# A change to a kernel

A Trainium2 kernel in raw Bass. Each change is traced through the code before it is run; then its result is given, and at the end why.

## The inputs

From the reference program:

~~~python
D_MODEL = 1024
BATCH = 1
SEQ = 512
DEPTH = 1
Q_BLOCK = 128
EPS = 1e-6
MLA_HEADS = 8
MLA_Q_LORA = 384
MLA_KV_LORA = 256
MLA_NOPE = 128
MLA_ROPE = 64
MLA_V = 128
ROPE_BASE = 10000.0
DSA_HEADS = 8
DSA_HEAD_DIM = 128
IDX_HEADS = 8
IDX_DIM = 64
DSA_TOPK_MAX = 256
NSA_HEADS = 8
NSA_GROUPS = 2
NSA_HEAD_DIM = 128
CMP_STRIDE = 16
CMP_LEN = 2 * CMP_STRIDE
CMP_HIDDEN = 256
SEL_BLOCK = 64
SEL_COUNT = 16
WINDOW = 512
REL_BUCKETS = 32
REL_MAX_DIST = 128
REL_HEADS = DSA_HEADS + NSA_HEADS
MEM_LEN = 256
CROSS_HEADS = 4
CROSS_HEAD_DIM = D_MODEL // CROSS_HEADS
D_FF = 4 * D_MODEL
N_BRANCH = 3
BRANCH_WIDTH = D_MODEL
NORM_PRE_MIX, NORM_POST_MIX, NORM_PRE_CROSS, NORM_MEM, NORM_POST_CROSS, NORM_PRE_MLP, NORM_POST_MLP = 0, 1, 2, 3, 4, 5, 6
N_NORMS = 7
D_IN = sum(IN_WIDTHS)
kernel_name = 'hybrid_mla_dsa_nsa_gated_block'
_drawn_inputs = setup_inputs
def setup_inputs(seed: int = 0) -> dict:
    key = jax.random.key(seed)
    ks = jax.random.split(key, 20)
    f32 = jnp.float32
    def nrm(k, shape):
        return jax.random.normal(k, shape, f32)
    def w(k, shape, fan_in):
        return nrm(k, shape) * fan_in ** -0.5
    dk = NSA_HEAD_DIM
    return {
        'x': nrm(ks[0], (BATCH, SEQ, D_MODEL)),
        'mem': nrm(ks[1], (BATCH, MEM_LEN, D_MODEL)),
        'positions': jnp.tile(jnp.arange(SEQ, dtype=jnp.int32)[None, :], (BATCH, 1)),
        'rel_bias': 0.5 * nrm(ks[2], (REL_BUCKETS, REL_HEADS)),
        'norm_gains': 1.0 + 0.05 * nrm(ks[3], (DEPTH, N_NORMS, D_MODEL)),
        'w_in': w(ks[4], (DEPTH, D_MODEL, D_IN), D_MODEL),
        'mla_q_norm': 1.0 + 0.05 * nrm(ks[5], (DEPTH, MLA_Q_LORA)),
        'mla_kv_norm': 1.0 + 0.05 * nrm(ks[6], (DEPTH, MLA_KV_LORA)),
        'mla_w_uq': w(ks[7], (DEPTH, MLA_Q_LORA, MLA_HEADS * (MLA_NOPE + MLA_ROPE)), MLA_Q_LORA),
        'mla_w_ukv': w(ks[8], (DEPTH, MLA_KV_LORA, MLA_HEADS * (MLA_NOPE + MLA_V)), MLA_KV_LORA),
        'nsa_cmp_pos': 0.5 * nrm(ks[9], (DEPTH, 2, CMP_LEN, dk)),
        'nsa_cmp_w1': w(ks[10], (DEPTH, 2, CMP_LEN * dk, CMP_HIDDEN), CMP_LEN * dk),
        'nsa_cmp_w2': w(ks[11], (DEPTH, 2, CMP_HIDDEN, dk), CMP_HIDDEN),
        'w_branch': w(ks[12], (DEPTH, N_BRANCH, BRANCH_WIDTH, D_MODEL), BRANCH_WIDTH),
        'w_out': w(ks[13], (DEPTH, D_MODEL, D_MODEL), D_MODEL),
        'cross_wq': w(ks[14], (DEPTH, D_MODEL, D_MODEL), D_MODEL),
        'cross_wkv': w(ks[15], (DEPTH, D_MODEL, 2 * D_MODEL), D_MODEL),
        'cross_wo': w(ks[16], (DEPTH, D_MODEL, D_MODEL), D_MODEL),
        'mlp_w1': w(ks[17], (DEPTH, D_MODEL, D_FF), D_MODEL),
        'mlp_w2': w(ks[18], (DEPTH, D_FF, D_MODEL), D_FF),
    }
def setup_inputs(seed=0):
    import zlib
    import numpy as np
    out = dict(_drawn_inputs(seed))
    spreads = {}
    factors = {'mla_q_norm': 3.792, 'mla_kv_norm': 2.708}
    for name, (base, spread) in spreads.items():
        noise = np.random.default_rng([zlib.crc32(name.encode()), seed]).standard_normal(out[name].shape)
        drawn = base * np.exp(spread * noise) if base else spread * noise
        out[name] = __import__('jax').numpy.asarray(drawn.astype(out[name].dtype))
    for name, factor in factors.items():
        out[name] = (out[name] * factor).astype(out[name].dtype)
    return out
~~~

## The kernel

This version passes the check below. Parts that the changes do not touch are left out, as marked.

~~~python
from contextlib import ExitStack
import numpy as np
import concourse.bass as bass
import concourse.mybir as mybir
F32 = mybir.dt.float32
F32R = mybir.dt.float32r
I32 = mybir.dt.int32
ALU = mybir.AluOpType
ACT = mybir.ActivationFunctionType
AX = mybir.AxisListType.X
P = 128
T = 512
NT = T // P
D = 1024
KD = D // P
EPS = 1e-6
# ... lines 17 to 19 left out
DQ, DKV, ROPE = 384, 256, 64
# ... lines 21 to 23 left out
MEM = 256
NC = T // 16 - 1
FF = 4 * D
SW = 256
GROUPS = D // SW
# ... lines 29 to 34 left out
def shape_constants():
    n = np.arange(T - 1, -1, -1)
    exact = 16
    far = exact + (np.log(np.maximum(n, 1) / exact) / np.log(128 / exact) * exact).astype(np.int64)
    bucket = np.where(n < exact, n, np.minimum(far, 31))
# ... lines 40 to 46 stand in the diff
    late = (np.arange(NC) * 16 + 31)[None, None, :] > t[:, :, None]
    return {
        "c_ident": np.eye(P, dtype=np.float32),
        "c_onehot": onehot,
        "c_turn": turn,
# ... lines 52 to 54 left out
def layer(nc, a, out):
# ... lines 56 to 58 left out
    def at(name, shape, kb, dt=F32):
        return nc.alloc_sbuf_tensor_at(name, shape, dt, offset=base + int(kb * KB))
    def sem(name):
        return ctx.enter_context(nc.semaphore(name))
    with ctx:
        raw = [at(f"raw{i}", [P, KD, SW], 8 * i) for i in range(2)]
        wh = [at(f"weight_high{i}", [P, KD, SW], 16 + 8 * i, F32R) for i in range(2)]
        wl = [at(f"weight_low{i}", [P, KD, SW], 32 + 8 * i, F32R) for i in range(2)]
        hTH = at("hidden_high", [P, KD, T], 48, F32R)
        hTL = at("hidden_low", [P, KD, T], 64, F32R)
# ... lines 69 to 75 left out
        probsT = at("probsT", [P, 3, T], 160)
        xN = at("x_rows", [P, NT, D], 96)
        latN = at("latent_rows", [P, NT, 704], 80)
# ... lines 79 to 85 stand in the diff
        strip0 = at("causal_strip", [P, T], 150)
        posI = at("positions_int", [P, T], 154, I32)
# ... lines 88 to 94 stand in the diff
        strips = at("bias_strips", [P, 2, 2, T], 170)
        biased = at("selection_strips", [P, 2, UNIT], 178)
        kcT = at("kcT", [P, 2, T], 128)
# ... lines 98 to 119 left out
        XT = at("residual", [P, KD, T], 80)
# ... lines 121 to 135 left out
        ident = at("ident", [P, P], 206)
        small = at("small", [P, 288], 206.5)
        gains = small[:, 0:61]
        posT = small[:, 61:125]
        stat = small[:, 125:133]
        rstat = small[:, 133:141]
# ... lines 142 to 145 left out
        turn = small[:, 205:207]
# ... lines 147 to 152 left out
        eps = small[:, 279:280]
        spare = small[:, 280:281]
        gainRows = at("gain_rows", [64, P], 128)
# ... lines 156 to 162 stand in the diff
        G = [ps("dense0", [P, 2, T]), ps("dense1", [P, 2, T])]
        S = [ps("score0", [P, T]), ps("score1", [P, T])]
        PT = ps("turned", [P, T])
        OT = ps("attended", [P, T])
        SCORE = [S[0], S[1], PT]
        TURNED = [PT, S[0]]
        ATT = [S[1], OT]
        def flat(tile):
            return tile[:, :, :].rearrange("p k c -> p (k c)")
        def wide(tile, k, c):
            return flat(tile)[:, 0:k * c].rearrange("p (k c) -> p k c", c=c)
        win = a["w_in"][0].rearrange("(k p) c -> p k c", p=P)
        def square_slab(w, c0, c1, k0=0):
            return [(w[:, k0:k0 + KD, c0:c1], lambda t: t[:, :, 0:c1 - c0])]
# ... lines 177 to 181 left out
        slabs, slab_at = [], {}
        def slab(name, pieces):
            slab_at[name] = len(slabs)
            slabs.append(pieces)
        slab(("lat", 0), square_slab(win, 0, 256))
        slab(("lat", 1), square_slab(win, 256, 512))
# ... lines 188 to 197 stand in the diff
        def merge_slabs(b):
            for n in range(GROUPS):
                slab(("bg", b, n), square_slab(win, C_BG + b * D + n * SW, C_BG + b * D + (n + 1) * SW))
                slab(("bp", b, n), square_slab(rows("w_branch", b), n * SW, (n + 1) * SW))
# ... lines 202 to 208 left out
        def nsa_slab(name, i):
# ... lines 210 to 213 left out
            else:
                c0, c1 = {"kk": (C_KS, C_KW), "vv": (C_VS, C_VW)}[name]
# ... lines 216 to 248 left out
        halved |= {slab_at[name] for name in (("lat", 0), ("kk", 0), ("vv", 0), ("cq", 0), ("wo", 1),
                                              ("co", 2), ("co", 3))}
        split_at = [s + 1 + sum(h <= s for h in halved) for s in range(SLABS)]
# ... lines 252 to 273 stand in the diff
        def part(s):
            events[0] += 1
            used_at[s] = events[0]
        def product(name, taker, s=None):
            product_at[name] = len(takers)
            takers.append(taker)
            part(s)
            ready_at[name] = events[0]
        product("setup", "V")
        for i in range(4):
# ... lines 284 to 293 stand in the diff
            product(("m1", p), "A", slab_at["uq", p])
            product(("m2", p), "V", slab_at["uq", p])
            product(("m3", p), "A", slab_at["ukv", p])
            product(("m4", p), "A", slab_at["ukv", p])
# ... lines 298 to 333 left out
        for f in range(2):
            for n in range(8):
                product(("up", f, n), "A", slab_at["up", f, n])
            for n in range(GROUPS):
                part(slab_at["down", f, n, 0])
                product(("down", f, n), "A" if f == 0 else "V", slab_at["down", f, n, 1])
        for i in range(4):
            product(("out", i), "A")
        taken_count = [takers[:i + 1].count(t) for i, t in enumerate(takers)]
        UNITS_MLA, UNITS_DSA = 8, 16
        NSA_TILES = 4 * NT + 2
# ... lines 345 to 350 stand in the diff
        loaded = [sem("slab_loaded0"), sem("slab_loaded1")]
        high_ready = sem("slab_high_ready")
        low_ready = sem("slab_low_ready")
        product_ready = sem("product_ready")
        taken = {"A": sem("product_taken_by_act"), "V": sem("product_taken_by_dve")}
# ... lines 356 to 359 left out
        x_scaled = sem("x_rows_scaled")
# ... lines 361 to 363 left out
        hidden_high = sem("hidden_high_ready")
        bias_row_ready = sem("bias_row_ready")
        scratch_written = sem("scratch_written")
        angle_ready = sem("angle_ready")
        sine_ready = sem("sine_ready")
# ... lines 369 to 371 left out
        index_ready = sem("index_scores_ready")
# ... lines 373 to 436 left out
        def out_row(w):
            return w[0].rearrange("(t p) d -> p t d", p=P)
        @block.sync
# ... lines 440 to 446 stand in the diff
            sp.dma_start(posRows[:, :], a["nsa_cmp_pos"][0].rearrange("n l d -> (n l) d")).then_inc(s_setup, 16)
            sp.dma_start(tab[:, :], a["rel_bias"]).then_inc(s_setup, 16)
            sp.dma_start(onehot[:, :], a["c_onehot"]).then_inc(s_setup, 16)
            def load(s):
                if s >= 2:
                    sp.wait_ge(low_ready, split_at[s - 2])
                for src, view in slabs[s]:
                    sp.dma_start(view(raw[s % 2]), src).then_inc(loaded[s % 2], 16)
            for s in range(2):
                load(s)
            sp.dma_start(turn, a["c_turn"]).then_inc(s_pos, 16)
            sp.dma_start(posI[:, :], a["positions"][0].partition_broadcast(P)).then_inc(s_pos, 16)
# ... lines 459 to 472 left out
        def _(pe):
            def free(g):
                if g >= 2:
                    pe.wait_ge(taken[takers[g - 2]], taken_count[g - 2])
# ... lines 477 to 483 left out
            def t_mode(s, dst, cols, chunks, act, wait_chunk=None, k0=0, k_all=None, w0=0):
                high, low = wh[s % 2], wl[s % 2]
                k_all = k_all or chunks
                slab_half(s, 0)
                for k in range(chunks):
                    if s in halved and k == KD // 2:
                        slab_half(s, 1)
                    if wait_chunk:
                        wait_chunk(k)
                    for b, c in enumerate(cols):
# ... lines 494 to 503 stand in the diff
                        mm = blocks3(dst(t), (act[0][:, k0 + k, t * P:(t + 1) * P], act[1][:, k0 + k, t * P:(t + 1) * P]),
                                     (cols(high, k), cols(low, k)), k == 0, k == chunks - 1)
                return mm
            def two(g):
                return [G[g % 2][:, 0, :], G[g % 2][:, 1, :]]
            def pair_cols(c0=0, c1=P):
                return [lambda t, k: t[:, k, c0:c0 + P], lambda t, k: t[:, k, c1:c1 + P]]
            def tokens_out(g):
                v = G[g % 2][:, :, :].rearrange("p b (t c) -> p (b t) c", c=SW)
                return lambda t: v[:, t, :]
            hT = (hTH, hTL)
            both = pair_cols()
# ... lines 516 to 552 stand in the diff
                free(g)
                for b in range(2 if i < 2 else 1):
                    for t in range(NT):
                        c = (2 * i + b) * P
# ... lines 557 to 571 stand in the diff
                if n >= 3:
                    pe.wait_ge(score_taken, n - 2)
                for j, (q, k) in enumerate(terms):
                    mm = pe.matmul(SCORE[n % 3][:, 0:cols], q, k, start=j == 0, stop=j == len(terms) - 1)
                mm.then_inc(score_ready, 1)
            def attend(heads, m):
                def turn_tile(unit, probs_of, i0, rows, m):
# ... lines 579 to 581 left out
                    for i in range(i0, NT):
                        mm = pe.transpose(TURNED[m % 2][0:rows, (i - i0) * P:(i - i0 + 1) * P], probs_of(i), ident[:, :])
                    mm.then_inc(turned_ready, 1)
                def value_tile(att, first, last, value, i0, rows, m):
# ... lines 586 to 588 left out
                    mm = pe.matmul(ATT[att % 2][:, i0 * P:T], value, probsT[0:rows, m % 3, 0:T - i0 * P],
# ... lines 590 to 601 left out
            def causal_parts(unit, slot, value_of):
                def block(j):
                    return lambda i: probs[:, slot, TRI[i] + j * P:TRI[i] + (j + 1) * P]
# ... lines 605 to 611 stand in the diff
            def mla_v(p):
                s = slab_at["ukv", p]
                g = product_at["m4", p]
                free(g)
                v = G[g % 2][:, :, :].rearrange("p b (t h c) -> p (b t) h c", h=2, c=P)
                n_mode(s, lambda t: v[:, t, :, :],
                       lambda t, k: wide(t, 2, 512)[:, k, :].rearrange("p (h c) -> p h c", c=256)[:, :, P:2 * P],
                       2, (latH[:, 3:5, :], latL[:, 3:5, :])).then_inc(product_ready, 1)
            for p in range(4):
                s = slab_at["uq", p]
                g = product_at["m1", p]
                free(g)
                if p == 0:
                    pe.wait_ge(taken["V"], taken_count[product_at["latT", 2]])
# ... lines 626 to 632 stand in the diff
                t_mode(s, two(g), [lambda t, k: wide(t, 2, 512)[:, k, 0:P], lambda t, k: wide(t, 2, 512)[:, k, 256:384]],
                       2, (latH[:, 3:5, :], latL[:, 3:5, :])).then_inc(product_ready, 1)
# ... lines 635 to 638 left out
                pe.wait_ge(taken["V"], taken_count[product_at["m2", p]])
                pe.wait_ge(taken["A"], taken_count[product_at["m3", p]])
# ... lines 641 to 651 stand in the diff
            def merge(b, last_values):
                for n in range(GROUPS):
                    g = product_at["bg", b, n]
                    free(g)
                    t_mode(slab_at["bg", b, n], two(g), both, KD, hT).then_inc(product_ready, 1)
# ... lines 657 to 660 left out
                    t_mode(slab_at["bp", b, n], two(g), both, KD, (oTH, oTL),
                           lambda k: pe.wait_ge(attended_taken, 8 * b + k + 1)).then_inc(product_ready, 1)
# ... lines 663 to 694 left out
            def hidden_rows(kv, c):
# ... lines 696 to 699 left out
                for k in range(KD):
# ... lines 701 to 703 left out
                    mm = blocks3(S[kv][:, 0:SW], (flatH[kv][:, l:l + P], flatL[kv][:, l:l + P]),
                                 (wh[s % 2][:, k, :], wl[s % 2][:, k, :]), c + k == 0, c == 3 and k == KD - 1)
                mm.then_inc(product_ready, 1)
            def turn_hidden():
# ... lines 708 to 710 left out
                for kv in range(2):
                    for k in range(2):
                        col = (2 * kv + k) * 2 * NC
                        mm = pe.transpose(G[g % 2][:, 0, col:col + 2 * NC], hidR[:, kv, k * P:(k + 1) * P],
                                          ident[0:2 * NC, 0:2 * NC])
                mm.then_inc(product_ready, 1)
            def compress():
# ... lines 718 to 723 left out
                for r in range(2):
                    for k in range(2):
                        mm = pe.matmul(G[g % 2][0:NC, 1, r * P:(r + 1) * P], hid[:, 1, k, r * NC:(r + 1) * NC], cmpW2[:, 1, k, :],
# ... lines 727 to 754 left out
            for p in range(4):
# ... lines 756 to 773 left out
                for h in range(2):
                    pe.wait_ge(score_taken, n - 2)
                    for i in range(NT):
                        mm = pe.matmul(SCORE[n % 3][:, i * 32:i * 32 + NC], qT[:, h, i * P:(i + 1) * P],
# ... lines 778 to 802 left out
            def post_squares(j, last_squares):
# ... lines 804 to 808 left out
                for b in range(2):
                    mm = pe.matmul(PT[:, :], ones[:, :], outSquare[j][:, (GROUPS - 1) % 2, b, :], start=False, stop=b == 1)
                mm.then_inc(post_sum[j], 1)
            def out_projection(j, name, act, wait_chunk, begun=0):
                for n in range(GROUPS):
# ... lines 814 to 820 left out
                    k0 = begun if n < 2 else 0
# ... lines 822 to 842 left out
            def cross_values(n):
                pe.wait_ge(cprobs_ready, n + 1)
                pe.wait_ge(cross_taken, (n + 1) * NT)
                for j in range(2):
                    if n:
                        pe.wait_ge(cprobsT_ready, 2 * n)
                    for i in range(NT):
                        mm = pe.transpose((PT, S[0])[j][:, i * P:(i + 1) * P], probX[:, i, j * P:(j + 1) * P], ident[:, :])
# ... lines 851 to 853 left out
                for b in range(2):
                    for j in range(2):
                        pe.wait_ge(cprobsT_ready, 2 * n + j + 1)
                        mm = pe.matmul((OT, S[1])[b][:, :], vxN[:, j, n * SW + b * P:n * SW + (b + 1) * P], probXT[:, j, :],
                                       start=j == 0, stop=j == 1)
                    mm.then_inc(catt_ready, 1)
            for n in range(GROUPS):
# ... lines 861 to 866 left out
                for i in range(NT):
# ... lines 868 to 872 left out
                    for b in range(2):
                        mm = pe.matmul(S[m % 2][:, 0:MEM], qT[:, b, i * P:(i + 1) * P], kxT[:, 2 * n + b, :], start=b == 0, stop=b == 1)
# ... lines 875 to 896 left out
            for i in range(4):
# ... lines 898 to 902 left out
                for c in range(2):
                    for t in range(NT):
                        mm = pe.transpose(v(t)[:, c * P:(c + 1) * P], XT[:, 2 * i + c, t * P:(t + 1) * P], ident[:, :])
                mm.then_inc(product_ready, 1)
        @block.scalar
        def _(act):
            roots = [0]
            def ready(name):
                act.wait_ge(product_ready, ready_at[name])
            def copy(dst, src, scale=1.0):
                return nc.scalar.activation(dst, src, ACT.Copy, scale=scale)
            def high(s):
                if s >= SLABS:
                    return
                act.wait_ge(loaded[s % 2], landed[s])
                if s >= 2:
                    act.wait_ge(product_ready, used_at[s - 2])
                if s in halved:
                    for dst, src in half_pieces(s, wh[s % 2], raw[s % 2]):
                        copy(dst, src).then_inc(high_ready, 1)
                    return
                for dst, src in split_pieces(s, wh[s % 2], raw[s % 2]):
                    ins = copy(dst, src)
                ins.then_inc(high_ready, 1)
            def bank(name):
                return G[product_at[name] % 2]
            def root(tile):
                nc.scalar.activation(tile, tile, ACT.Sqrt).then_inc(root_done, 1)
                roots[0] += 1
            junk = vN[:, :, :].rearrange("p t c -> p (t c)")
# ... lines 933 to 938 stand in the diff
                    act.wait_ge(xsum_ready, t)
                nc.scalar.activation(junk, xN[:, t, :], ACT.Square, accum_out=stat[:, t:t + 1]).then_inc(xsum_ready, 1)
# ... lines 941 to 955 stand in the diff
            for i in range(2):
                ready(("lat", i))
                copy(latN[:, :, i * SW:(i + 1) * SW], bank(("lat", i))[:, :, :].rearrange("p b (t c) -> p (b t) c", c=SW)).then_inc(taken["A"], 1)
                high(i + 2)
            ready(("lat", 2))
            v = bank(("lat", 2))[:, :, :].rearrange("p b (t c) -> p (b t) c", c=SW)
            copy(iw, v[:, :, P:P + 8])
            copy(gateN[:, :, :], v[:, :, P + 8:P + 32])
            copy(latN[:, :, 512:640], v[:, :, 0:P]).then_inc(taken["A"], 1)
            high(slab_at["lat", 2] + 2)
            act.wait_ge(taken["A"], 3)
            for t in range(NT):
                if t:
                    act.wait_ge(latsum_ready, t)
                nc.scalar.activation(junk[:, 0:DQ], latN[:, t, 0:DQ], ACT.Square, accum_out=stat[:, t:t + 1])
                nc.scalar.activation(junk[:, DQ:DQ + DKV], latN[:, t, DQ:DQ + DKV], ACT.Square,
# ... lines 972 to 983 stand in the diff
                    c = 2 * i + b
                    ins = copy(latH[:, c, :], bank(("latT", i))[:, b, :], gains[:, 56 + c:57 + c])
                ins.then_inc(lat_high, 1)
            n = 0
            for i in range(1, NT):
                for h in range(8):
                    act.wait_ge(index_ready, n + 1)
                    if n >= 2:
                        act.wait_ge(index_added, n - 1)
                    nc.scalar.activation(relu[:, n % 2, 0:(i + 1) * P], S[n % 2][:, 0:(i + 1) * P], ACT.Relu).then_inc(index_taken, 1)
# ... lines 994 to 1001 left out
            def turned(heads, m):
                def head_out(att):
                    act.wait_ge(attended_ready, att + 1)
                    copy(oTH[:, att % 8, :], ATT[att % 2][:, :]).then_inc(attended_high, 1)
                waiting = None
                for att, tiles in heads:
                    for n, (rows, cols) in enumerate(tiles):
                        act.wait_ge(turned_ready, m + 1)
                        copy(probsT[0:rows, m % 3, 0:cols], TURNED[m % 2][0:rows, 0:cols]).then_inc(probsT_ready, 1)
                        m += 1
                        if n == 0 and waiting is not None:
                            head_out(waiting)
# ... lines 1014 to 1020 stand in the diff
                copy(qT[:, :, :], bank(("m1", p))[:, :, :]).then_inc(taken["A"], 1)
                ready(("m2", p))
                high(s + 2)
                ready(("m3", p))
                copy(kT[:, :, :], bank(("m3", p))[:, :, :]).then_inc(taken["A"], 1)
# ... lines 1026 to 1031 left out
                copy(vN[:, :, :], bank(("m4", p))[:, :, :].rearrange("p b (t c) -> p (b t) c", c=SW)).then_inc(taken["A"], 1)
# ... lines 1033 to 1247 left out
        def _(dve):
            steps = [0]
            V = nc.vector
            def link(ins):
                steps[0] += 1
                ins.then_inc(dve_step, 1)
                dve.wait_ge(dve_step, steps[0])
            def ready(name):
                dve.wait_ge(product_ready, ready_at[name])
            def bank(name):
                return G[product_at[name] % 2]
            def low(s):
                if s >= SLABS:
                    return
                if s in halved:
                    halves = zip(half_pieces(s, wl[s % 2], raw[s % 2]), half_pieces(s, wh[s % 2], raw[s % 2]))
                    for n, ((dst, src), (hi, _)) in enumerate(halves):
                        dve.wait_ge(high_ready, split_at[s] - 1 + n)
                        V.tensor_tensor(dst, src, hi.bitcast(F32), ALU.subtract).then_inc(low_ready, 1)
                    return
                dve.wait_ge(high_ready, split_at[s])
                pieces = zip(split_pieces(s, wl[s % 2], raw[s % 2]), split_pieces(s, wh[s % 2], raw[s % 2]))
                for (dst, src), (hi, _) in pieces:
                    ins = V.tensor_tensor(dst, src, hi.bitcast(F32), ALU.subtract)
                ins.then_inc(low_ready, 1)
            def rest(dst, src, hi, gain):
                return V.scalar_tensor_tensor(dst, src, gain, hi.bitcast(F32), ALU.mult, ALU.subtract)
# ... lines 1275 to 1304 stand in the diff
            MAGIC = 1.5 * 2.0 ** 23
            C1 = 6.28125
            C2 = 2 * np.pi - C1
            PI = 3.1415925
            for dst, quarter in ((sinT, 0.0), (cosT, 0.25)):
# ... lines 1310 to 1312 left out
                link(V.scalar_tensor_tensor(dst[:, :], turns[:, :], -C1, angle[:, :], ALU.mult, ALU.add))
                link(V.scalar_tensor_tensor(dst[:, :], turns[:, :], -C2, dst[:, :], ALU.mult, ALU.add))
                ins = V.tensor_scalar(dst[:, :], dst[:, :], PI, -PI, ALU.min, ALU.max)
            ins.then_inc(angle_ready, 1)
            def rotate(name, dst):
# ... lines 1318 to 1326 stand in the diff
            root_arg(nstat[:, 0:4], stat[:, 0:4], DQ)
# ... lines 1328 to 1335 stand in the diff
                V.tensor_scalar(latN[:, t, 0:DQ], latN[:, t, 0:DQ], rstat[:, t:t + 1], None, ALU.mult)
                V.tensor_scalar(latN[:, t, DQ:DQ + DKV], latN[:, t, DQ:DQ + DKV], rstat[:, 4 + t:5 + t], None,
                                ALU.mult).then_inc(lat_scaled, 1)
            low(slab_at["iq", 0] + 2)
# ... lines 1340 to 1348 stand in the diff
                    c = 2 * i + b
                    ins = rest(latL[:, c, :], bank(("latT", i))[:, b, :], latH[:, c, :], gains[:, 56 + c:57 + c])
                ins.then_inc(taken["V"], 1)
            dve.wait_ge(s_strip0, 16)
            dve.wait_ge(taken["A"], taken_count[product_at["lat", 2]])
# ... lines 1354 to 1356 left out
            for i in range(1, NT):
                for h in range(8):
# ... lines 1359 to 1362 left out
                    else:
                        dve.wait_ge(index_added, n)
                        ins = V.scalar_tensor_tensor(iscore_of(i), r, iw[:, i, h:h + 1], iscore_of(i), ALU.mult, ALU.add)
# ... lines 1366 to 1380 left out
            def softmax_in(n, slot, bias_of, scale=1.0):
                for i in range(NT):
                    cols = (i + 1) * P
# ... lines 1384 to 1390 left out
            def normalise(u, slot, gate=None):
# ... lines 1392 to 1394 left out
                if gate is not None:
                    link(ins)
                    ins = V.tensor_tensor(r, r, gate, ALU.mult)
# ... lines 1398 to 1418 left out
            def merge(b):
                for n in range(GROUPS):
# ... lines 1421 to 1430 left out
                    if b:
# ... lines 1432 to 1434 left out
                        ins = V.tensor_tensor(gated[:, :, :], bank(("bp", b, n))[:, :, :], sig[:, :, :], ALU.mult)
                    else:
                        ins = V.tensor_tensor(merged[:, 2 * n:2 * n + 2, :], bank(("bp", b, n))[:, :, :], sig[:, :, :], ALU.mult)
# ... lines 1438 to 1471 left out
            for kv, src in enumerate((kcT, vcT)):
# ... lines 1473 to 1476 left out
                for r in range(2):
                    row = src[:, r, :]
                    window = bass.AP(row.tensor, row.offset, [row.ap[0], (1, 32), (16, NC)])
                    ins = V.tensor_tensor(flat_[:, r, :, :], window, posT[:, kv * 32:(kv + 1) * 32].unsqueeze(2).broadcast_to((P, 32, NC)), ALU.add)
# ... lines 1481 to 1483 left out
                for r in range(2):
                    f = (slice(None), slice(None), slice(r * NC, (r + 1) * NC))
                    ins = V.tensor_tensor(vl[f], flat_[:, r, :, :], vh[f].bitcast(F32), ALU.subtract)
# ... lines 1487 to 1626 left out
            for f in range(2):
# ... lines 1628 to 1632 left out
                for n in range(GROUPS):
                    s = slab_at["down", f, n, 0]
                    low(s + 2)
                    if f:
                        ready(("down", f, n))
                        y = yT[:, 2 * n:2 * n + 2, :]
                        V.tensor_tensor(y, bank(("down", f, n))[:, :, :], y, ALU.add).then_inc(taken["V"], 1)
                    low(s + 3)
            post(2, 6)
        @block.gpsimd
# ... lines 1643 to 1649 stand in the diff
                pool.dma_start(strips[:, k % 2, :, :], src).then_inc(strips_loaded[k % 2], 16)
            pool.wait_ge(scratch_written, 16)
            pool.wait_ge(product_ready, ready_at["m4", 3])
# ... lines 1653 to 1655 left out
            for p in range(4):
# ... lines 1657 to 1661 left out
                for h in range(2):
                    for i in range(1, NT):
                        cols = (i + 1) * P
                        ins = Q.tensor_tensor(biased[:, h, TRI[i]:TRI[i] + cols], strips[:, p % 2, h, T - cols:],
# ... lines 1666 to 1742 left out
~~~

## The check

Each version is built for the chip and then run in the instruction-level simulator with its race detector on. The run must end, and the outputs must be finite and agree with the reference within bounds. A version can fail by a data race, a semaphore race, a deadlock, NaN or inf, wrong values, a read of memory that it has not written, or a refusal by the build. The simulator fills memory that was never written with NaN and refuses most reads of bytes that still belong to an earlier tile. The race detector takes semaphore waits and drains, with what follows from them, as order. Queue order serves between TensorE's matmuls and transposes, except in the row-tile case below; on another engine it does not order a compute instruction's write after an earlier compute instruction's read, whatever the distance. It also counts as data races, when nothing orders them, two engines on one PSUM bank and 32-partition quadrant, reads included; two matmuls from different row tiles of one tiling mode into one bank and quadrant; and two Pool instructions in which different Q7 cores both read or both write the same 16 partitions, the cores being counted from each operand's start partition. A wait on an engine's compute instruction covers its earlier compute instructions. Most reads of SBUF or PSUM bytes last written under another tensor's name are refused, padding included.

## Change 1, to the kernel above

~~~diff
--- before.py
+++ after.py
@@ -40,7 +40,7 @@
     onehot = (bucket[None, :] == np.arange(32)[:, None]).astype(np.float32)
     row = np.arange(P)
     freq = np.float32(10000.0) ** (-(np.arange(0, ROPE, 2, dtype=np.float32)) / np.float32(ROPE))
-    turn = np.stack([freq[row % 32], np.where(row % 64 < 32, -1.0, 1.0)], 1).astype(np.float32)
+    turn = np.stack([freq[row % 32], np.where(row < 64, 1.0, -1.0)], 1).astype(np.float32)
     strip = np.zeros((P, T), np.float32)
     strip[:, T - P:] = np.where(row[None, :] > row[:, None], NEG, 0.0)
     t = np.arange(T).reshape(NT, P).T
@@ -79,7 +79,7 @@
         latH = at("latent_high", [P, 5, T], 170, F32R)
         latL = at("latent_low", [P, 5, T], 180, F32R)
         qrT = at("q_rope", [P, T], 190)
-        krT = at("k_rope", [P, T], 192)
+        krT = [at("k_rope_even", [P, T], 192), at("k_rope_odd", [P, T], 124)]
         cosT = at("cosT", [P, T], 194)
         sinT = at("sinT", [P, T], 196)
         ropeTmp = at("rope_tmp", [P, T], 198)
@@ -88,7 +88,8 @@
         angle = at("angle", [P, T], 156)
         turns = at("turns", [P, T], 158)
         iqT = at("index_q", [P, 4, T], 112)
-        ikT = at("index_k", [P, T], 120)
+        ikT = [at(f"index_k{i}", [P, T], 120 + 2 * i) for i in range(2)]
+        gainRow = at("gain_row", [P, D], 124)
         iscore = at("index_score", [P, UNIT - P], 152)
         relu = at("index_relu", [P, 2, T], 200)
         selb = at("selection_bias", [P, UNIT - P], 200)
@@ -156,7 +157,7 @@
         posRows = at("pos_rows", [64, P], 128.5)
         tab = at("bias_table", [32, 16], 129)
         onehot = at("onehot", [32, T], 130)
-        biasRow = at("bias_row", [16, T + P], 132)
+        biasRow = at("bias_row", [16, T + P], 166)
         ones = at("ones", [P, P], 205.5)
         def ps(name, shape):
             return ctx.enter_context(nc.psum_tensor(name, shape, F32))
@@ -188,10 +189,10 @@
         slab(("lat", 2), [(win[:, :, 512:512 + P], lambda t: t[:, :, 0:P]),
                           (win[:, :, C_IK + 64:C_IK + 72], lambda t: t[:, :, P:P + 8]),
                           (win[:, :, C_NG:C_NG + 24], lambda t: t[:, :, P + 8:P + 32])])
-        slab(("kr",), square_slab(win, C_LAT + DQ + DKV, C_LAT + DQ + DKV + ROPE))
+        slab(("krik",), [(win[:, :, C_LAT + DQ + DKV:C_LAT + DQ + DKV + ROPE], lambda t: t[:, :, 0:ROPE]),
+                         (win[:, :, C_IK:C_IK + 64], lambda t: t[:, :, ROPE:P])])
         slab(("iq", 0), square_slab(win, C_IQ, C_IQ + 256))
         slab(("iq", 1), square_slab(win, C_IQ + 256, C_IQ + 512))
-        slab(("ik",), square_slab(win, C_IK, C_IK + 64))
         for p in range(4):
             slab(("uq", p), [(rows("mla_w_uq")[:, :, p * 384:(p + 1) * 384], lambda t: wide(t, 3, 384))])
             slab(("ukv", p), [(rows("mla_w_ukv")[:, :, p * 512:(p + 1) * 512], lambda t: wide(t, 2, 512))])
@@ -252,22 +253,17 @@
         def half_pieces(s, dst, src):
             return [(dst[:, k:k + KD // 2, :], src[:, k:k + KD // 2, :]) for k in (0, KD // 2)]
         def split_pieces(s, dst, src):
-            def doubled(c, n, c0, width=128):
-                return [(dst[:, :, c + h * 64:c + h * 64 + n], src[:, :, c0:c0 + n]) for h in range(width // 64)]
             if s == slab_at["lat", 2]:
                 return [(dst[:, :, 0:P + 32], src[:, :, 0:P + 32])]
-            if s == slab_at["kr",]:
-                return doubled(0, 64, 0) + doubled(128, 32, 32) + doubled(160, 32, 0)
+            if s == slab_at["krik",]:
+                return [(dst[:, :, 0:P], src[:, :, 0:P])]
             if slab_at["uq", 0] <= s < slab_at["uq", 0] + 8 and (s - slab_at["uq", 0]) % 2 == 0:
-                d = wide(dst, 3, 512).rearrange("p k (q h c) -> p k q h c", q=2, h=2, c=128)[:, :, 0]
-                e = wide(dst, 3, 512)[:, :, 256:512].rearrange("p k (q h c) -> p k q h c", q=2, h=2)
+                d = wide(dst, 3, 384)[:, :, 0:256].rearrange("p k (h c) -> p k h c", h=2)
+                e = wide(dst, 3, 384)[:, :, 256:384].rearrange("p k (x h c) -> p k x h c", x=2, h=2)
                 r = wide(src, 3, 384).rearrange("p k (h c) -> p k h c", c=192)
-                return [(d, r[:, :, :, 0:128]), (e[:, :, 0], r[:, :, :, 128:192]),
-                        (e[:, :, 1, :, 0:32], r[:, :, :, 160:192]), (e[:, :, 1, :, 32:64], r[:, :, :, 128:160])]
+                return [(d, r[:, :, :, 0:128]), (e[:, :, 0], r[:, :, :, 128:160]), (e[:, :, 1], r[:, :, :, 160:192])]
             if slab_at["ukv", 0] <= s < slab_at["ukv", 0] + 8 and (s - slab_at["ukv", 0]) % 2 == 0:
                 return [(wide(dst, 2, 512), wide(src, 2, 512))]
-            if s == slab_at["ik",]:
-                return doubled(0, 64, 0)
             return [(dst[:, :, :], src[:, :, :])]
         product_at, takers, ready_at, used_at = {}, [], {}, {}
         events = [0]
@@ -284,10 +280,9 @@
             product(("x", i), "V")
         for i in range(3):
             product(("lat", i), "A", slab_at["lat", i])
-        product("krope", "V", slab_at["kr",])
+        product("krik", "V", slab_at["krik",])
         product(("iq", 0), "A", slab_at["iq", 0])
         product(("iq", 1), "V", slab_at["iq", 1])
-        product("ik", "V", slab_at["ik",])
         for i in range(3):
             product(("latT", i), "V")
         for p in range(4):
@@ -345,6 +340,11 @@
         TILE_NSA = UNITS_DSA * NT
         INDEX_TILES = 3 * 8
         s_setup = sem("setup_loaded")
+        s_ident = sem("ident_loaded")
+        s_gain = sem("gain_row_loaded")
+        eps_ready = sem("eps_ready")
+        rope_zeroed = sem("rope_keys_zeroed")
+        index_zeroed = sem("index_keys_zeroed")
         s_x = [sem(f"x_loaded{t}") for t in range(NT)]
         s_pos = sem("positions_loaded")
         s_strip0 = sem("causal_strip_loaded")
@@ -440,7 +440,6 @@
         def _(sp):
             for t in range(NT):
                 sp.dma_start(xN[:, t, :], out_row(a["x"])[:, t, :]).then_inc(s_x[t], 16)
-            sp.dma_start(ident[:, :], a["c_ident"]).then_inc(s_setup, 16)
             sp.dma_start(gainRows[0:56, :], a["norm_gains"][0].rearrange("n (k p) -> (n k) p", p=P)).then_inc(s_setup, 16)
             sp.dma_start(gainRows[56:59, :], a["mla_q_norm"][0].rearrange("(k p) -> k p", p=P)).then_inc(s_setup, 16)
             sp.dma_start(gainRows[59:61, :], a["mla_kv_norm"][0].rearrange("(k p) -> k p", p=P)).then_inc(s_setup, 16)
@@ -494,10 +493,12 @@
                         mm = blocks3(dst[b], (c(high, w0 + k), c(low, w0 + k)), (act[0][:, k0 + k, :], act[1][:, k0 + k, :]),
                                      k0 + k == 0, k0 + k == k_all - 1)
                 return mm
-            def n_mode(s, dst, cols, chunks, act, tiles=NT, k0=0):
+            def n_mode(s, dst, cols, chunks, act, tiles=NT, k0=0, wait_tile=None):
                 high, low = wh[s % 2], wl[s % 2]
                 slab_half(s, 0)
                 for t in range(tiles):
+                    if wait_tile:
+                        wait_tile(t)
                     for k in range(chunks):
                         if s in halved and t == 0 and k == KD // 2:
                             slab_half(s, 1)
@@ -516,37 +517,35 @@
             def all_cols(t, k):
                 return t[:, k, :]
             g = product_at["setup"]
-            pe.wait_ge(s_setup, 7 * 16)
+            pe.wait_ge(s_ident, 16)
+            pe.wait_ge(s_setup, 6 * 16)
             pe.transpose(G[0][:, 0, 0:61], gainRows[0:61, :], ident[0:61, 0:61])
             pe.transpose(G[0][:, 0, 64:128], posRows[:, :], ident[0:64, 0:64])
             pe.matmul(G[0][0:16, 1, :], tab[:, :], onehot[:, :], start=True, stop=True).then_inc(product_ready, 1)
-            for i in range(4):
-                g = product_at["x", i]
-                free(g)
-                for b in range(2):
-                    for t in range(NT):
-                        pe.wait_ge(x_scaled, t + 1)
-                        mm = pe.transpose(G[g % 2][:, b, t * P:(t + 1) * P], xN[:, t, (2 * i + b) * P:(2 * i + b + 1) * P], ident[:, :])
+            for t in range(NT):
+                g = product_at["x", t]
+                free(g)
+                pe.wait_ge(x_scaled, t + 1)
+                for k in range(KD):
+                    mm = pe.transpose(G[g % 2][:, k // 4, k % 4 * P:(k % 4 + 1) * P], xN[:, t, k * P:(k + 1) * P], ident[:, :])
                 mm.then_inc(product_ready, 1)
-            pe.wait_ge(taken["V"], taken_count[product_at["x", 3]])
+            def hidden_tile(t):
+                pe.wait_ge(taken["V"], taken_count[product_at["x", t]])
             for i in range(2):
                 g, s = product_at["lat", i], slab_at["lat", i]
                 free(g)
-                n_mode(s, tokens_out(g), all_cols, KD, hT).then_inc(product_ready, 1)
+                n_mode(s, tokens_out(g), all_cols, KD, hT, wait_tile=None if i else hidden_tile).then_inc(product_ready, 1)
             g, s = product_at["lat", 2], slab_at["lat", 2]
             free(g)
             v = tokens_out(g)
             n_mode(s, lambda t: v(t)[:, 0:P + 32], lambda t, k: t[:, k, 0:P + 32], KD, hT).then_inc(product_ready, 1)
-            g = product_at["krope"]
+            g = product_at["krik"]
             free(g)
-            t_mode(slab_at["kr",], two(g), both, KD, hT).then_inc(product_ready, 1)
+            t_mode(slab_at["krik",], two(g)[0:1], both[0:1], KD, hT).then_inc(product_ready, 1)
             for i in range(2):
                 g = product_at["iq", i]
                 free(g)
                 t_mode(slab_at["iq", i], two(g), both, KD, hT).then_inc(product_ready, 1)
-            g, s = product_at["ik"], slab_at["ik",]
-            free(g)
-            t_mode(s, two(g)[0:1], pair_cols(0)[0:1], KD, hT).then_inc(product_ready, 1)
             pe.wait_ge(lat_scaled, NT)
             for i in range(3):
                 g = product_at["latT", i]
@@ -557,15 +556,14 @@
                         mm = pe.transpose(G[g % 2][:, b, t * P:(t + 1) * P], latN[:, t, c:c + P], ident[:, :])
                 mm.then_inc(product_ready, 1)
             pe.wait_ge(taken["A"], taken_count[product_at["iq", 0]])
-            pe.wait_ge(taken["V"], taken_count[product_at["ik"]])
+            pe.wait_ge(taken["V"], taken_count[product_at["iq", 1]])
             n = 0
             for i in range(1, NT):
                 for h in range(8):
                     if n >= 2:
                         pe.wait_ge(index_taken, n - 1)
-                    r = slice(64 * (h % 2), 64 * (h % 2) + 64)
-                    pe.matmul(S[n % 2][:, 0:(i + 1) * P], iqT[r, h // 2, i * P:(i + 1) * P],
-                              ikT[r, 0:(i + 1) * P], start=True, stop=True).then_inc(index_ready, 1)
+                    pe.matmul(S[n % 2][:, 0:(i + 1) * P], iqT[:, h // 2, i * P:(i + 1) * P],
+                              ikT[h % 2][:, 0:(i + 1) * P], start=True, stop=True).then_inc(index_ready, 1)
                     n += 1
             pe.wait_ge(index_taken, INDEX_TILES)
             def score_tile(n, terms, cols):
@@ -605,7 +603,7 @@
                 return [(unit, block(j), j, P, value_of(j)) for j in range(NT)]
             lat = (latH, latL)
             def uq_cols(c):
-                return lambda t, k: wide(t, 3, 512)[:, k, c:c + P]
+                return lambda t, k: wide(t, 3, 384)[:, k, c:c + P]
             def mla_values(p):
                 attend([(2 * p + h, causal_parts(2 * p + h, h, lambda j, h=h: vN[:, j, h * P:(h + 1) * P]))
                         for h in range(2)], 8 * p)
@@ -626,7 +624,7 @@
                 t_mode(s, two(g), [uq_cols(0), uq_cols(128)], 3, lat).then_inc(product_ready, 1)
                 g = product_at["m2", p]
                 free(g)
-                t_mode(s, two(g), [uq_cols(256), uq_cols(384)], 3, lat).then_inc(product_ready, 1)
+                t_mode(s, two(g)[0:1], [uq_cols(256)], 3, lat).then_inc(product_ready, 1)
                 s = slab_at["ukv", p]
                 g = product_at["m3", p]
                 free(g)
@@ -641,11 +639,10 @@
                 if p:
                     pe.wait_ge(attended_taken, 2 * p - 1)
                 for h in range(2):
-                    r = slice(64 * h, 64 * h + 64)
                     for i in range(NT):
                         q = slice(i * P, (i + 1) * P)
                         score_tile((2 * p + h) * NT + i, [(qT[:, h, q], kT[:, h, 0:(i + 1) * P]),
-                                                          (qrT[r, q], krT[r, 0:(i + 1) * P])], (i + 1) * P)
+                                                          (qrT[:, q], krT[h][:, 0:(i + 1) * P])], (i + 1) * P)
                 if p:
                     mla_v(p)
             pe.wait_ge(taken["A"], taken_count[product_at["m4", 3]])
@@ -933,6 +930,13 @@
             def x_root(t):
                 act.wait_ge(xroot_ready, t + 1)
                 root(nstat[:, t:t + 1])
+            def x_high(t):
+                ready(("x", t))
+                copy(hTH[:, :, t * P:(t + 1) * P], bank(("x", t))[:, :, :].rearrange("p b (k c) -> p (b k) c", c=P)).then_inc(hidden_high, 1)
+            nc.scalar.dma_start(ident[:, :], a["c_ident"]).then_inc(s_ident, 16)
+            nc.scalar.dma_start(gainRow[:, :], a["norm_gains"][0, 0].partition_broadcast(P)).then_inc(s_gain, 16)
+            act.wait_ge(eps_ready, 1)
+            nc.scalar.activation(spare, eps, ACT.Sqrt)
             for t in range(NT):
                 act.wait_ge(s_x[t], 16)
                 if t:
@@ -941,15 +945,11 @@
                 if t:
                     x_root(t - 1)
             x_root(NT - 1)
-            act.wait_ge(taken["V"], 1)
-            for i in range(4):
-                ready(("x", i))
-                for b in range(2):
-                    c = 2 * i + b
-                    ins = copy(hTH[:, c, :], bank(("x", i))[:, b, :], gains[:, c:c + 1])
-                ins.then_inc(hidden_high, 1)
-                if i % 2:
-                    high(i // 2)
+            x_high(0)
+            high(0)
+            for t in range(1, NT):
+                x_high(t)
+            high(1)
             act.wait_ge(angle_ready, 1)
             nc.scalar.activation(sinT[:, :], sinT[:, :], ACT.Sin)
             nc.scalar.activation(cosT[:, :], cosT[:, :], ACT.Sin).then_inc(sine_ready, 1)
@@ -972,12 +972,11 @@
                                      accum_out=stat[:, 4 + t:5 + t]).then_inc(latsum_ready, 1)
             act.wait_ge(latsum_ready, NT + 1)
             root(nstat[:, 0:8])
-            high(slab_at["kr",] + 2)
+            high(slab_at["krik",] + 2)
             ready(("iq", 0))
             copy(iqT[:, 0:2, :], bank(("iq", 0))[:, :, :]).then_inc(taken["A"], 1)
             high(slab_at["iq", 0] + 2)
             high(slab_at["iq", 1] + 2)
-            high(slab_at["ik",] + 2)
             for i in range(3):
                 ready(("latT", i))
                 for b in range(2 if i < 2 else 1):
@@ -1014,7 +1013,6 @@
                     waiting = att
                 head_out(waiting)
             causal = [(P, T - j * P) for j in range(NT)]
-            act.wait_ge(scratch_written, 16)
             for p in range(4):
                 s = slab_at["uq", p]
                 ready(("m1", p))
@@ -1275,30 +1273,33 @@
             def root_arg(dst, src, width):
                 return V.tensor_scalar(dst, src, 1.0 / width, EPS, ALU.mult, ALU.add)
             V.memset(biasRow[:, T:], NEG)
-            V.memset(eps, EPS)
+            V.memset(eps, EPS).then_inc(eps_ready, 1)
             def x_scale(t):
                 dve.wait_ge(root_done, t + 1)
                 link(V.reciprocal(rstat[:, t:t + 1], nstat[:, t:t + 1]))
-                V.tensor_scalar(xN[:, t, :], xN[:, t, :], rstat[:, t:t + 1], None, ALU.mult).then_inc(x_scaled, 1)
+                if t == 0:
+                    dve.wait_ge(s_gain, 16)
+                V.scalar_tensor_tensor(xN[:, t, :], xN[:, t, :], rstat[:, t:t + 1], gainRow[:, :], ALU.mult, ALU.mult).then_inc(x_scaled, 1)
+            def x_low(t):
+                c = slice(t * P, (t + 1) * P)
+                dve.wait_ge(hidden_high, t + 1)
+                V.tensor_tensor(hTL[:, :, c], bank(("x", t))[:, :, :].rearrange("p b (k c) -> p (b k) c", c=P),
+                                hTH[:, :, c].bitcast(F32), ALU.subtract).then_inc(taken["V"], 1)
             for t in range(NT):
                 dve.wait_ge(xsum_ready, t + 1)
                 root_arg(nstat[:, t:t + 1], stat[:, t:t + 1], D).then_inc(xroot_ready, 1)
                 if t:
                     x_scale(t - 1)
-            x_scale(NT - 1)
             ready("setup")
             b0 = bank("setup")
             V.tensor_copy(gains, b0[:, 0, 0:61])
             V.tensor_copy(posT, b0[:, 0, 64:128])
             V.tensor_copy(biasRow[:, 0:T], b0[0:16, 1, :]).then_inc(taken["V"], 1)
-            for i in range(4):
-                dve.wait_ge(hidden_high, i + 1)
-                for b in range(2):
-                    c = 2 * i + b
-                    ins = rest(hTL[:, c, :], bank(("x", i))[:, b, :], hTH[:, c, :], gains[:, c:c + 1])
-                ins.then_inc(taken["V"], 1)
-                if i % 2:
-                    low(i // 2)
+            x_scale(NT - 1)
+            for t in range(NT):
+                x_low(t)
+            low(1)
+            low(slab_at["lat", 0] + 2)
             dve.wait_ge(s_pos, 32)
             link(V.tensor_copy(angle[:, :], posI[:, :]))
             link(V.tensor_scalar(angle[:, :], angle[:, :], turn[:, 0:1], None, ALU.mult))
@@ -1318,9 +1319,24 @@
                 ready(name)
                 b = bank(name)
                 V.tensor_tensor(dst[:, :], b[:, 0, :], cosT[:, :], ALU.mult)
-                link(V.tensor_tensor(ropeTmp[:, :], b[:, 1, :], sinT[:, :], ALU.mult))
+                V.tensor_tensor(ropeTmp[0:64, :], b[64:128, 0, :], sinT[64:128, :], ALU.mult)
+                link(V.tensor_tensor(ropeTmp[64:128, :], b[0:64, 0, :], sinT[0:64, :], ALU.mult))
                 V.tensor_tensor(dst[:, :], dst[:, :], ropeTmp[:, :], ALU.add).then_inc(taken["V"], 1)
-            low(slab_at["lat", 0] + 2)
+            def rotate_key():
+                ready("krik")
+                b = bank("krik")
+                V.tensor_tensor(turns[0:64, :], b[0:64, 0, :], cosT[0:64, :], ALU.mult)
+                V.scalar_tensor_tensor(ropeTmp[0:32, :], b[32:64, 0, :], -1.0, sinT[32:64, :], ALU.mult, ALU.mult)
+                link(V.tensor_tensor(ropeTmp[32:64, :], b[0:32, 0, :], sinT[0:32, :], ALU.mult))
+                link(V.tensor_tensor(turns[0:64, :], turns[0:64, :], ropeTmp[0:64, :], ALU.add))
+                dve.wait_ge(rope_zeroed, 2)
+                for h in range(2):
+                    for x in range(2):
+                        r = 64 * x + 32 * h
+                        V.tensor_copy(krT[h][r:r + 32, :], turns[32 * x:32 * x + 32, :])
+                dve.wait_ge(index_zeroed, 2)
+                V.tensor_copy(ikT[0][0:64, :], b[64:128, 0, :])
+                V.tensor_copy(ikT[1][64:128, :], b[64:128, 0, :]).then_inc(taken["V"], 1)
             low(slab_at["lat", 1] + 2)
             low(slab_at["lat", 2] + 2)
             dve.wait_ge(latsum_ready, NT)
@@ -1328,8 +1344,8 @@
             root_arg(nstat[:, 4:8], stat[:, 4:8], DKV).then_inc(latsum_ready, 1)
             dve.wait_ge(sine_ready, 1)
             link(V.tensor_scalar(sinT[:, :], sinT[:, :], turn[:, 1:2], None, ALU.mult))
-            rotate("krope", krT)
-            low(slab_at["kr",] + 2)
+            rotate_key()
+            low(slab_at["krik",] + 2)
             dve.wait_ge(root_done, 5)
             link(V.reciprocal(rstat[:, 0:8], nstat[:, 0:8]))
             for t in range(NT):
@@ -1340,9 +1356,6 @@
             ready(("iq", 1))
             V.tensor_copy(iqT[:, 2:4, :], bank(("iq", 1))[:, :, :]).then_inc(taken["V"], 1)
             low(slab_at["iq", 1] + 2)
-            ready("ik")
-            V.tensor_copy(ikT[:, :], bank("ik")[:, 0, :]).then_inc(taken["V"], 1)
-            low(slab_at["ik",] + 2)
             for i in range(3):
                 dve.wait_ge(lat_high, i + 1)
                 for b in range(2 if i < 2 else 1):
@@ -1643,7 +1656,16 @@
         def _(pool):
             Q = nc.gpsimd
             adds = [0]
-            pool.wait_ge(taken["V"], 1)
+            for t in ikT:
+                Q.memset(t[:, :], 0.0).then_inc(index_zeroed, 1)
+            Q.memset(krT[0][:, :], 0.0).then_inc(rope_zeroed, 1)
+            for k in range(2):
+                pool.wait_ge(high_ready, k + 1)
+                c = slice(k * KD // 2, (k + 1) * KD // 2)
+                Q.tensor_tensor(wl[0][:, c, :], raw[0][:, c, :], wh[0][:, c, :].bitcast(F32), ALU.subtract).then_inc(low_ready, 1)
+            pool.wait_ge(x_scaled, NT)
+            Q.memset(krT[1][:, :], 0.0).then_inc(rope_zeroed, 1)
+            pool.wait_ge(taken["A"], taken_count[product_at["m1", 0]])
             pool.dma_start(scratch, biasRow[:, :].unsqueeze(1).broadcast_to((16, P, T + P))).then_inc(scratch_written, 16)
             def load_strips(k):
                 src = bass.AP(scratch.tensor, 2 * k * P * (T + P) + P - 1, [(T + P - 1, P), (P * (T + P), 2), (1, T)])
~~~

### Trace

1. Hunks in order.
- `turn`: sign column becomes +1 for rows below 64, else -1.
- `krT`: two tiles, 192 and 124 KB. `ikT`: two tiles, 120 and 122 KB. New `gainRow` at 124 KB. `biasRow` moves from 132 to 166 KB.
- Slabs: `kr` and `ik` merge into `krik`; `split_pieces` repacks `uq` as 3 x 384.
- Products: `krope` and `ik` become `krik`.
- New semaphores: `s_ident`, `s_gain`, `eps_ready`, `rope_zeroed`, `index_zeroed`.
- SP: the `ident` load leaves `s_setup`.
- PE: x is turned per token tile, `n_mode` gains `wait_tile`, and index and rope scores contract over 128 rows.
- ACT: issues two DMAs, a Sqrt into `spare`, and `x_high`; drops waits on `taken["V"]` and `scratch_written`.
- DVE: `x_scale` applies the gain; `x_low`, `rotate_key`; `low(0)` is gone.
- Pool: zeroes four tiles, computes the low part of slab 0 in two halves, and issues the scratch DMA later.

2. Rotation. Does the new row layout still rotate properly? Query rows are 64x + 32h + c, and `freq[row % 32]` gives c. `ropeTmp[0:64]` is `b[64:128] * sinT[64:128]`, sign -1, giving x1 cos - x2 sin. Rows 64:128 take `b[0:64] * sinT[0:64]`, sign +1. For the key, rows 0:32 use -1.0 times `sinT[32:64]`, whose sign is +1, so the result agrees. The copies put half x at `r = 64 * x + 32 * h`, matching the query rows of head h; the others are zero. The values agree.

3. Repacked `uq`. `d` covers columns 0:256 by head and `e` covers 256:384 as x, h, 32. `uq_cols(0)`, `uq_cols(128)` and `uq_cols(256)` read exactly those. 3 x 384 = 1152 elements fit in 2048. Consistent.

4. Setup count. Six loads remain on `s_setup`: three into `gainRows`, then `posRows`, `tab` and `onehot`. That matches `6 * 16`. `ident` is covered by `pe.wait_ge(s_ident, 16)`.

5. Bytes at 124 KB. `gainRow` spans 124 to 128, and `krT[1]` 124 to 126. Does the memset meet a pending read? `pool.wait_ge(x_scaled, NT)` follows all four reads of `gainRow`, and DVE waits `rope_zeroed` at 2 before writing `krT`. The first user of `gainRow` waits `s_gain`. The index key has `index_zeroed` at 2. These close.

6. `biasRow` at 166 to 168.5 KB clears `probsT` (160 to 166) and `latH` (170). Lines 69 to 75, holding other tiles, are left out, so nothing further is claimed there. The Pool wait on the m1 take follows the DVE setup copy through `latT`, so the row is written before the DMA.

7. The x products. Indices are setup 0 and x0 to x3 1 to 4. x0 uses G1 without a wait. x1 uses G0 after `taken["V"]` reaches 1. x2 waits for 2, x3 for 3, and lat0 (index 5) for 4.
DVE runs `x_scale(0)` to `x_scale(2)`, the setup copies, `x_scale(3)`, then `x_low(0)` onward. ACT supplies `hidden_high` in the same order. No cycle appears. Chunk k lands at bank k//4, column 128(k%4), which `"p b (k c) -> p (b k) c"` restores. `hidden_tile(t)` waits for counts 2 to 5 before tile t is read, and lat1 follows all of them. `x_low` reads only after ACT has finished with that tile. Closed.

8. Low half of slab 0. It is halved, so `split_at[0] = 0 + 1 + 1 = 2` and `split_at[1] = 3`. ACT's `high(0)` raises `high_ready` to 1 and 2, and `high(1)` to 3.
Pool waits `high_ready` at 1 and 2, subtracts chunks 0:4 and 4:8, and adds `.then_inc(low_ready, 1)` to each. DVE then runs `low(1)`: `dve.wait_ge(high_ready, split_at[s])` with 3, then one increment of the same `low_ready`.

9. Is DVE's increment for slab 1 ordered after Pool's two? Before `low(1)` DVE waits `xsum_ready`, `root_done`, `s_gain`, product_ready for setup, `hidden_high` up to 4, and `high_ready` at 3. ACT's `high(1)` waits only for `loaded[1]`, since s is below 2, after the x products.
PE's x products wait `x_scaled` and `taken["V"]`, not `low_ready`. Pool's work is upstream of none of these. `index_zeroed` and `rope_zeroed` are waited later, in `rotate_key`. No path runs from Pool's second subtraction to DVE's increment.

10. Who waits on it? SP's `load(2)` has `sp.wait_ge(low_ready, split_at[0])`, value 2. One schedule: Pool finishes half 0 (1), DVE finishes slab 1 (2), Pool's half 1 still runs. SP then issues a DMA into `raw[0]` while Pool reads `raw[0][:, 4:8, :]`.
PE's `slab_half` body is left out, but SP's printed line is enough: value 2 can be reached by {Pool, Pool} or {Pool, DVE}. In the earlier version every increment of `low_ready` shown came from DVE, in order, so this ambiguity is new.

11. Do later slabs close it? `high(2)` waits `product_ready` for `used_at[0]`, so slab 2 follows PE's use of slab 0. That helps later counts, but the wait for 2 stands before it. Pool may be faster in practice; ACT has three more x copies between `high(0)` and `high(1)`. That is timing, not order.

12. Remaining places. `spare` is written after `eps_ready`, and the later ACT wait on `xsum_ready` covers it. ACT's use of `gains` in `latT` follows DVE's `lat_scaled` and PE. PSUM operands in `rotate_key` belong to DVE, one PSUM input each. Pool's compute touches only SBUF.

13. Weighing. The one fault found is the shared count `low_ready`, incremented by Pool and DVE with nothing between them. The wait for 2 on SP is ambiguous on the order graph, whatever the timing. The consequence on `raw[0]` is a data race, but the cause met first is a wait that different increments can meet. The forecast is a semaphore race.

Verdict before the run: it fails with a semaphore race (chance of passing: 7 in 100).

### Result

The version failed with a semaphore race.

~~~text
SemaphoreRace: DVE (I-9977) increments semaphore 115:slab_low_ready from 2 to 3 and is not ordered after SP (I-155)'s wait for it >= 2, which can be met by Pool (I-11739) (incremented it to 1), Pool (I-11741) (incremented it to 2) and also by Pool (I-11739) (incremented it to 1) and this update: on hardware the wait may pass after either.
~~~

## Trying a fix

Steps 9 and 10 found this: semaphore 115 is `low_ready`, I-155 SP's wait for 2 in `load(2)`, I-11739 and I-11741 Pool's two halves, I-9977 DVE's `low(1)`. DVE must wait for both Pool increments; there, every later `low` is covered too.

~~~diff
--- before.py
+++ after.py
@@ -1299,4 +1299,5 @@
             for t in range(NT):
                 x_low(t)
+            dve.wait_ge(low_ready, split_at[0])
             low(1)
             low(slab_at["lat", 0] + 2)
~~~

Only Pool raises `low_ready` before this wait for `split_at[0]`, which is 2, so DVE's increment to 3 comes after both that SP's wait counts. Pool needs only ACT's `high(0)`, whose x products do not need `low(1)`, so no cycle forms. The counts stay unchanged and no space is added. The remaining risk is a fault that the first one hid, likely at `biasRow` or 124 KB, where neighbouring tiles are left out. A pass is likely. Chance of passing: 83 in 100.

The patched version deadlocked.

~~~text
DeadlockException: Deadlock detected!
simulate(): machine quiescent with 20 timeline(s) still parked — deadlock:
  core 0 I-10001: parked on DeviceAcquire { device: Engine { engine: DVE, component: WAIT_STAGE }, role: OTHER, parts: DeviceParts { mask: 65535, mode: 0 } }
  core 0 I-10003: parked on DeviceAcquire { device: Engine { engine: DVE, component: ISSUE_QUEUE }, role: OTHER, parts: DeviceParts { mask: 65535, mode: 0 } }
  core 0 I-11746: parked on SemWait { wait: SyncWait { sync_type: semaphore, id: 117, ant_name: Some("product_taken_by_act"), wait_mode: sem_ge_imm, wait_value: Some(5), wait_reg: None }, receive_overhead_ns: 8 }
  core 0 I-162: parked on SemWait { wait: SyncWait { sync_type: semaphore, id: 115, ant_name: Some("slab_low_ready"), wait_mode: sem_ge_imm, wait_value: Some(4), wait_reg: None }, receive_overhead_ns: 0 }
[cut]
~~~

### A second try, on top of the first

The race is gone, and a deadlock that it hid shows; the message is cut and prints four of 20 timelines. I-162 is SP's `load(4)`, waiting for `low_ready` at `split_at[2]`, which is 4: slab 2 has no low part. I-10001 and I-10003 are stuck behind DVE, and I-11746 is Pool's later wait for the m1 take. The change moved `low(slab_at["lat", 0] + 2)`, slab 2, ahead of the angle code. It waits for ACT's `high(2)`, which follows `act.wait_ge(angle_ready, 1)`, and `angle_ready` is raised by DVE after that `low`. Each waits for the other. One repair is to let DVE raise `angle_ready` first. Returning only this call to its place before `low(slab_at["lat", 1] + 2)` does so; the later `low` calls already follow the angle.

~~~diff
--- before.py
+++ after.py
@@ -1301,5 +1301,4 @@
             dve.wait_ge(low_ready, split_at[0])
             low(1)
-            low(slab_at["lat", 0] + 2)
             dve.wait_ge(s_pos, 32)
             link(V.tensor_copy(angle[:, :], posI[:, :]))
@@ -1339,4 +1338,5 @@
                 V.tensor_copy(ikT[0][0:64, :], b[64:128, 0, :])
                 V.tensor_copy(ikT[1][64:128, :], b[64:128, 0, :]).then_inc(taken["V"], 1)
+            low(slab_at["lat", 0] + 2)
             low(slab_at["lat", 1] + 2)
             low(slab_at["lat", 2] + 2)
~~~

DVE now raises `angle_ready` after `low(1)`. ACT can run the sines, copy lat 0 and split slab 2, after which DVE raises `low_ready` to 4 and SP loads slab 4. Slabs 3 to 7 then alternate as their takes do, without a cycle. The order of increments on `low_ready` and its counts are unchanged. What remains is a further hidden fault in bytes whose tiles are left out, such as those beside `biasRow`; a pass is likelier than not. Chance of passing: 82 in 100.

The patched version passed the check.

The run confirms both edits together; the patched version was not run on a chip. The second edit was not tested without the first. The patch cures the race and the cycle. DVE's `low(1)` gives up its overlap with Pool's halves, and `low(2)` loses its earlier place. ACT could instead wait for Pool's two increments before `high(1)`. The first forecast guessed at left-out tiles for the hidden fault; it lay in printed waits.

## Why change 1 failed

The rule, that no other increment may also meet a wait unless it is ordered after that wait or after the increments the wait counted, follows from the message and from how such waits count. Before the change DVE alone made the printed increments of `low_ready`, in its own order.

The second rule is that two engines must not each hold back the signal that the other waits for. The deadlock message bears this out together with the printed waits of ACT and DVE. Before the change the slab 2 subtraction stood after the code that raises `angle_ready`.

A chip would be harmed too: the message says the hardware wait may pass after either update, and `raw[0]` may then be overwritten under Pool's read. The cycle of waits would hang it.

The trace in hindsight. The forecast was right. Steps 8 to 10 decided it, and they hold. There is a gap, though: step 8 follows DVE only as far as `low(1)`, and step 7 looks for a cycle only among the x products, so the wait of `low(2)` against `angle_ready` was missed. Step 13 therefore reports one fault where the printed lines hold two, and the second showed only once the first was mended. The overwrite of `raw[0]` named in step 10 cannot happen in the patched version. Step 6 leaves lines 69 to 75 open, and step 10 leaves the body of `slab_half` open; the pass of the patched version shows no fault there in the simulator.

To carry over. When part of a counted semaphore's work moves to another engine, check that each wait value can be reached by only one set of increments. When a step is moved ahead of a handshake, as `low(2)` was ahead of `angle_ready`, follow both engines' waits for a cycle.
